# A change to a kernel

A Trainium2 kernel in Tile for eight cores. Each change is traced through the code before it is run; then its result is given, and at the end why.

## The inputs

From the reference program:

~~~python
D_MODEL = 1024
BATCH = 1
SEQ = 2048
DEPTH = 1
GDN_HEADS = 8
GDN_HEAD_DIM = 128
GDN_WIDTH = GDN_HEADS * GDN_HEAD_DIM
GDN_CONV = 4
CHUNK = 64
CONV_WIDTH = 1024
SHORT_CONV = 3
MIX_WIDTH = GDN_WIDTH + CONV_WIDTH
EPS = 1e-6
PROJ_SPLITS = (
    3 * GDN_WIDTH,
    GDN_WIDTH,
    GDN_HEADS,
    GDN_HEADS,
    CONV_WIDTH,
    CONV_WIDTH,
    CONV_WIDTH,
    CONV_WIDTH,
)
PROJ_WIDTH = sum(PROJ_SPLITS)
kernel_name = "hybrid_gdn_shortconv_block"
_drawn_inputs = setup_float32
def setup_float32(seed: int = 0) -> dict:
    key = jax.random.key(0)
    ks = jax.random.split(key, 12)
    f32 = jnp.float32
    x = jax.random.normal(ks[0], (BATCH, SEQ, D_MODEL), f32)
    norm_in_w = 1.0 + 0.02 * jax.random.normal(ks[1], (DEPTH, D_MODEL), f32)
    w_in = jax.random.normal(ks[2], (DEPTH, D_MODEL, PROJ_WIDTH), f32) * D_MODEL ** -0.5
    conv_qkv_w = jax.random.normal(ks[3], (DEPTH, GDN_CONV, 3 * GDN_WIDTH), f32) * GDN_CONV ** -0.5
    A_log = jnp.log(jax.random.uniform(ks[4], (DEPTH, GDN_HEADS), f32, minval=1.0, maxval=16.0))
    dt = jnp.exp(jax.random.uniform(ks[5], (DEPTH, GDN_HEADS), f32,
                                    minval=math.log(1e-3), maxval=math.log(1e-1)))
    dt_bias = dt + jnp.log(-jnp.expm1(-dt))
    gdn_norm_w = 1.0 + 0.02 * jax.random.normal(ks[6], (DEPTH, GDN_HEAD_DIM), f32)
    conv_w = jax.random.normal(ks[7], (DEPTH, SHORT_CONV, CONV_WIDTH), f32) * SHORT_CONV ** -0.5
    conv_b = 0.01 * jax.random.normal(ks[8], (DEPTH, CONV_WIDTH), f32)
    w_out = jax.random.normal(ks[9], (DEPTH, MIX_WIDTH, D_MODEL), f32) * MIX_WIDTH ** -0.5
    final_norm_w = 1.0 + 0.02 * jax.random.normal(ks[10], (D_MODEL,), f32)
    return {"x": x, "norm_in_w": norm_in_w, "w_in": w_in, "conv_qkv_w": conv_qkv_w,
            "A_log": A_log, "dt_bias": dt_bias, "gdn_norm_w": gdn_norm_w,
            "conv_w": conv_w, "conv_b": conv_b, "w_out": w_out,
            "final_norm_w": final_norm_w}
def setup_float32(seed=0):
    import zlib
    import numpy as np
    out = dict(_drawn_inputs(seed))
    spreads = {}
    factors = {'norm_in_w': 2.811, 'gdn_norm_w': 7.763, 'conv_b': 8.0, 'final_norm_w': 2.923}
    for name, (base, spread) in spreads.items():
        noise = np.random.default_rng([zlib.crc32(name.encode()), seed]).standard_normal(out[name].shape)
        drawn = base * np.exp(spread * noise) if base else spread * noise
        out[name] = jnp.asarray(drawn.astype(out[name].dtype))
    for name, factor in factors.items():
        out[name] = (out[name] * factor).astype(out[name].dtype)
    return out
def setup_inputs():
    return {k: jnp.asarray(v).astype(jnp.bfloat16) for k, v in setup_float32(0).items()}
~~~

## The kernel

This version passes the check below.

~~~python
from concourse import mybir
import concourse.bass as bass
BF = mybir.dt.bfloat16
F32 = mybir.dt.float32
I32 = mybir.dt.int32
AF = mybir.ActivationFunctionType
OP = mybir.AluOpType
GROUPS = [list(range(8))]
EPS = 1e-6
def input_shard_spec():
    return {}
def bc(ap, axis, n):
    u = ap.unsqueeze(axis)
    shp = list(u.shape)
    shp[axis] = n
    return u.to_broadcast(shp)
def kernel(tc, ins, outs):
    nc = tc.nc
    out = outs[0]
    x = ins["x"][0]
    w_in = ins["w_in"][0].rearrange("(k p) c -> p k c", p=128)
    w_out = ins["w_out"][0].rearrange("(k p) c -> p k c", p=128)
    cq = ins["conv_qkv_w"][0]
    cw = ins["conv_w"][0]
    pid = nc.sync.partition_id()
    from contextlib import ExitStack
    with ExitStack() as es:
        cst = es.enter_context(tc.sbuf_pool(name="cst", bufs=1))
        big = es.enter_context(tc.sbuf_pool(name="big", bufs=4))
        wk = es.enter_context(tc.sbuf_pool(name="wk", bufs=2))
        ps = es.enter_context(tc.psum_pool(name="ps", bufs=2))
        def mm(o, l, r, start=True, stop=True, **kw):
            return nc.tensor.matmul(o, lhsT=l, rhs=r, start=start, stop=stop, **kw)
        warm = cst.tile([128, 1], F32, name="warm")
        nc.vector.memset(warm[:], 0.0)
        nc.scalar.activation(out=warm[:], in_=warm[:], func=AF.Exp)
        xt = [wk.tile([128, 1024], BF, tag="yt", name="xt0", bufs=1), wk.tile([128, 1024], BF, tag="oz", name="xt1", bufs=1)]
        def loadx(h):
            nc.sync.dma_start(out=xt[h][:], in_=x.rearrange("(s q) d -> s q d", s=4)[2 * h:2 * h + 2, bass.ds(pid * 64, 64), :])
        loadx(0)
        loadx(1)
        COLS = [0, 1024, 2048, 3072, 6160, 5136, 4112, 7184]
        W = [cst.tile([128, 8, 128], BF, name=f"w{i}") for i in range(8)]
        def loadw(i):
            return nc.sync.dma_start(out=W[i][:], in_=w_in[:, :, bass.ds(pid * 128 + COLS[i], 128)])
        loadw(1)
        loadw(0)
        prm = cst.tile([32, 128], BF, name="prm")
        nc.vector.memset(prm[:], 0.0)
        prn = cst.tile([32, 128], BF, name="prn")
        nc.vector.memset(prn[:], 0.0)
        nc.scalar.dma_start(out=prn[0:8, :], in_=ins["norm_in_w"][0].rearrange("(k p) -> k p", p=128))
        nc.scalar.dma_start(out=prn[8:9, :], in_=ins["gdn_norm_w"][:, :])
        wab = cst.tile([128, 8, 16], BF, name="wab")
        nc.scalar.dma_start(out=wab[:], in_=w_in[:, :, 4096:4112])
        dtb = cst.tile([128, 8], BF, name="dtb")
        nc.scalar.dma_start(out=dtb[:], in_=ins["dt_bias"][:, :].to_broadcast([128, 8]))
        alg = cst.tile([128, 8], BF, name="alg")
        nc.scalar.dma_start(out=alg[:], in_=ins["A_log"][:, :].to_broadcast([128, 8]))
        def order(inst, dep, sync=True):
            tc.add_manual_dep(inst.ins, dep.ins.name, mybir.DependencyInfo(mybir.DependencyClass.Sync if sync else mybir.DependencyClass.NoSync, mybir.DependencyReason.DATA), reason="order")
        ET = mybir.EngineType
        man = ExitStack()
        man.enter_context(tc.manual_schedule(engines={ET.PE, ET.DVE, ET.Activation}))
        ji = cst.tile([128, 128], I32, name="ji")
        ii = cst.tile([128, 128], I32, name="ii")
        nc.gpsimd.iota(ji[:], [[0, 128]], base=0, channel_multiplier=1)
        nc.gpsimd.iota(ii[:], [[1, 128]], base=0, channel_multiplier=0)
        xi = cst.tile([128, 128], I32, name="xi")
        nc.vector.tensor_tensor(out=xi[:], in0=ji[:], in1=ii[:], op=OP.bitwise_xor)
        pairi = cst.tile([128, 128], I32, name="pairi")
        identf = cst.tile([128, 128], F32, name="identf")
        nc.vector.tensor_tensor(out=identf[:], in0=ji[:], in1=ii[:], op=OP.is_equal)
        ident = cst.tile([128, 128], BF, name="ident")
        nc.vector.tensor_copy(out=ident[:], in_=identf[:])
        uincl = cst.tile([128, 128], F32, name="uincl")
        nc.vector.tensor_tensor(out=uincl[:], in0=ji[:], in1=ii[:], op=OP.is_le)
        lstr = cst.tile([128, 128], F32, name="lstr")
        nc.vector.tensor_tensor(out=lstr[:], in0=ji[:], in1=ii[:], op=OP.is_gt)
        negm = cst.tile([128, 128], BF, name="negm")
        nc.vector.tensor_scalar(out=negm[:], in0=lstr[:], scalar1=-1e30, scalar2=None, op0=OP.mult)
        ustr = cst.tile([128, 128], F32, name="ustr")
        nc.vector.tensor_tensor(out=ustr[:], in0=ji[:], in1=ii[:], op=OP.is_lt)
        xu = cst.tile([128, 128], F32, name="xu")
        nc.vector.tensor_tensor(out=xu[:], in0=xi[:], in1=ustr[:], op=OP.mult)
        onef = cst.tile([128, 128], F32, name="onef")
        nc.vector.memset(onef[:], 1.0)
        oneb = cst.tile([128, 1], BF, name="oneb")
        nc.vector.memset(oneb[:], 1.0)
        nh = cst.tile([128, 8], F32, name="nh")
        nc.vector.memset(nh[:], -0.5)
        pair = cst.tile([128, 128], F32, name="pair")
        nc.vector.tensor_single_scalar(out=pairi[:], in_=xi[:], scalar=63, op=OP.bitwise_and)
        pair_inst = nc.vector.tensor_scalar(out=pair[:], in0=pairi[:], scalar1=0.0, scalar2=None, op0=OP.is_equal)
        oh = cst.tile([128, 16], BF, name="oh")
        ohi = cst.tile([128, 16], I32, name="ohi")
        nc.vector.tensor_single_scalar(out=ohi[:], in_=xi[:, 0:16], scalar=15, op=OP.bitwise_and)
        nc.vector.tensor_scalar(out=oh[:], in0=ohi[:], scalar1=0.0, scalar2=None, op0=OP.is_equal)
        gv3 = cst.tile([128, 112], F32, name="gv3")
        nc.vector.memset(gv3[:], 0.0)
        pn = ps.tile([128, 32], BF, tag="g", name="pn")
        nc.tensor.transpose(pn[:], prn[:], ident[0:32, 0:32])
        nw = cst.tile([128, 16], F32, name="nw")
        gnw = nw[:, 8:9]
        ss = cst.tile([128, 2], F32, name="ss")
        rstd = cst.tile([128, 2], F32, name="rstd")
        mine = [cst.tile([128, 2, 8, 64], BF, name=f"mine{h}") for h in range(2)]
        ev = [big.tile([128, 8, 8, 64], BF, tag="big", name=f"ev{s}") for s in range(4)]
        junk = cst.tile([128, 1024], BF, name="junk")
        pg = ps.tile([128, 2, 16], F32, tag="o", bufs=1, name="pg")
        mine_inst = []
        def gather(s, dep=None):
            if dep is not None:
                m = mine[s // 2][0:1, s % 2, 0, 0:1]
                order(nc.gpsimd.tensor_copy(out=m, in_=m), dep)
            with tc.collective(replica_groups=GROUPS, shared_outs=[ev[s][:]], sems=1, stream=f"ag{s}") as cc:
                (recv,) = cc.sems
                inc = cc.remote_dma_broadcast_einops(ev[s][:].rearrange("p r k t -> p r (k t)"), mine[s // 2][:, s % 2].rearrange("p k t -> p (k t)"), remote_sem=recv, repeat="R p f -> S p R f")
                cc.wait_inc(recv, inc, acquire=[ev[s][:]])
        pt = [None, None]
        def square(h):
            nc.scalar.activation(out=junk[:], in_=xt[h][:], func=AF.Square, accum_out=ss[:, h:h + 1])
        def rms(h):
            nc.vector.tensor_scalar(out=ss[:, h:h + 1], in0=ss[:, h:h + 1], scalar1=1.0 / 1024, scalar2=EPS, op0=OP.mult, op1=OP.add)
            return nc.gpsimd.tensor_tensor(out=rstd[:, h:h + 1], in0=ss[:, h:h + 1], in1=nh[:, 0:1], op=OP.pow)
        xs = [wk.tile([128, 1024], BF, tag="yo", name="xs0", bufs=1), junk]
        def scale(h):
            nc.vector.tensor_scalar(out=xs[h][:], in0=xt[h][:], scalar1=rstd[:, h:h + 1], scalar2=None, op0=OP.mult)
            pt[h] = ps.tile([128, 8, 128], BF, tag="g", name=f"pt{h}")
            for kb in range(8):
                nc.tensor.transpose(pt[h][:, kb, :], xs[h][:, kb * 128:(kb + 1) * 128], ident[:])
        def norm(h, s):
            mine_inst.append(nc.vector.tensor_tensor(out=mine[h][:, s], in0=pt[h][:, :, s * 64:s * 64 + 64], in1=bc(nw[:, 0:8], 2, 64), op=OP.mult))
        square(0)
        square(1)
        negA = cst.tile([128, 8], F32, name="negA")
        nc.scalar.activation(out=negA[:], in_=alg[:], func=AF.Exp)
        nc.scalar.activation(out=warm[:], in_=warm[:], func=AF.Softplus)
        rms(0)
        scale(0)
        rsi = rms(1)
        nc.vector.tensor_copy(out=nw[:], in_=pn[:, 0:16])
        scale(1)
        norm(0, 0)
        gather(0)
        norm(0, 1)
        norm(1, 0)
        norm(1, 1)
        for h in range(2):
            for kb in range(8):
                for s in range(2):
                    mm(pg[s * 64:s * 64 + 64, h, :], mine[h][:, s, kb, :], wab[:, kb, :], start=(kb == 0), stop=(kb == 7))
        E = []
        for l in range(1, 7):
            t = cst.tile([128, 4, 128], BF, name=f"E{l}")
            order(nc.gpsimd.tensor_copy(out=t[:], in_=bc(ident[:], 1, 4)), rsi, False)
            E.append(t)
        pre = cst.tile([128, 2, 8], F32, name="pre")
        gsend = cst.tile([128, 8, 2, 2], F32, name="gsend")
        gall = cst.tile([128, 8, 2, 2], F32, name="gall")
        nc.vector.tensor_tensor(out=pre[:], in0=pg[:, :, 8:16], in1=bc(dtb[:], 1, 2), op=OP.add)
        nc.scalar.activation(out=pre[:], in_=pre[:], func=AF.Softplus)
        nc.vector.tensor_copy(out=gsend[:, :, :, 0].rearrange("p s h -> p h s"), in_=pg[:, :, 0:8])
        gi = nc.vector.scalar_tensor_tensor(out=gsend[:, :, :, 1].rearrange("p s h -> p h s"), in0=pre[:], scalar=-1.0, in1=bc(negA[:], 1, 2), op0=OP.mult, op1=OP.mult)
        with tc.collective(replica_groups=GROUPS, shared_outs=[gall[:]], sems=1, stream="gate") as cc:
            (recv,) = cc.sems
            inc = cc.remote_dma_broadcast_einops(gall[:].rearrange("p r h k -> p r (h k)"), gsend[:].rearrange("p r h k -> p r (h k)"), remote_sem=recv, rearrange="R P S F -> S P R F")
            cc.wait_inc(recv, inc, acquire=[gall[:]])
        gather(1, gi)
        order(loadw(2), gi)
        nc.sync.dma_start(out=prm[8:20, :], in_=cq[:, :].rearrange("j (b c) -> j b c", b=3)[:, :, bass.ds(pid * 128, 128)])
        nc.sync.dma_start(out=prm[20:23, :], in_=cw[:, bass.ds(pid * 128, 128)])
        nc.sync.dma_start(out=prm[23:24, :], in_=ins["conv_b"][:, bass.ds(pid * 128, 128)])
        loadw(3)
        for i in range(4, 8):
            loadw(i)
        def late_loads(dep):
            fnw2 = cst.tile([128, 512], BF, name="fnw2")
            xr = [cst.tile([128, 512], BF, name=f"xr{q}") for q in range(4)]
            wo = cst.tile([128, 16, 1024], BF, name="wo")
            for i in (2, 3, 0, 1):
                order(nc.sync.dma_start(out=wo[:, 4 * i:4 * i + 4, :], in_=w_out[:, 4 * i:4 * i + 4, :]), dep)
            for hf in range(2):
                pr, sl = slice(hf * 64, hf * 64 + 64), slice(hf * 512, hf * 512 + 512)
                order(nc.sync.dma_start(out=fnw2[pr, :], in_=ins["final_norm_w"][sl].unsqueeze(0).to_broadcast([64, 512])), dep)
                for q in range(4):
                    order(nc.sync.dma_start(out=xr[q][pr, :], in_=x[bass.ds(pid * 64 + q * 512, 64), sl]), dep)
            return fnw2, xr, wo
        gl = []
        for l in range(8):
            t = cst.tile([128, 128], BF, name=f"gge{l}")
            nc.vector.tensor_scalar(out=t[:], in0=xu[:], scalar1=float(2 ** l), scalar2=None, op0=OP.is_ge)
            gl.append(t)
        msk = []
        for l in range(7):
            t = cst.tile([128, 128], BF, name=f"msk{l}")
            nc.vector.tensor_tensor(out=t[:], in0=gl[l][:], in1=gl[l + 1][:], op=OP.subtract)
            msk.append(t)
        beta = cst.tile([128, 16], F32, name="beta")
        gv = gv3[:, 0:16]
        DT = cst.tile([128, 16, 128], BF, name="DT")
        EGB = cst.tile([128, 16, 128], BF, name="EGB")
        eg3 = cst.tile([128, 3, 16], F32, name="eg3")
        gc = cst.tile([128, 16], F32, name="gc")
        exps = []
        def genG():
            pgp = ps.tile([128, 2, 2, 4, 2], F32, tag="g", name="pgp")
            for h in range(2):
                for s in range(2):
                    for e in range(2):
                        q = slice(s * 64, s * 64 + 64)
                        mm(pgp[e * 64:e * 64 + 64, h, s], identf[:, q], gall[:, e::2, h, :])
            for o in (0, 64, 96):
                nc.vector.tensor_copy(out=gv3[:, o:o + 16].rearrange("p (h s m) -> p h s m", h=2, s=2), in_=pgp[:, :, :, :, 1])
            nc.scalar.activation(out=beta[:].rearrange("p (h s m) -> p h s m", h=2, s=2), in_=pgp[:, :, :, :, 0], func=AF.Tanh, scale=0.5)
            yield
            pgT = ps.tile([112, 128], F32, tag="g", name="pgT")
            mm(pgT[:], gv3[:], uincl[:])
            pgc = ps.tile([128, 3, 16], F32, tag="g", name="pgc")
            mm(pgc[:, 0, :], uincl[:], gv)
            mm(pgc[:, 1, :], lstr[:], gv)
            mm(pgc[:, 2, :], onef[:], gv)
            gT = cst.tile([112, 128], BF, name="gT")
            gr = cst.tile([112, 128], F32, name="gr")
            nc.vector.tensor_copy(out=gT[:], in_=pgT[:])
            nc.vector.tensor_tensor(out=gr[64:112], in0=pgT[64:112], in1=gT[64:112], op=OP.subtract)
            nc.vector.tensor_copy(out=gT[64:112], in_=gr[64:112])
            nc.vector.tensor_tensor(out=gT[96:112], in0=gr[96:112], in1=gT[96:112], op=OP.subtract)
            nc.vector.tensor_scalar(out=gc[:], in0=pgc[:, 0, :], scalar1=-1.0, scalar2=None, op0=OP.mult)
            exps.append(nc.scalar.activation(out=eg3[:], in_=pgc[:], func=AF.Exp))
            yield
            for sb in range(4):
                cs = slice(sb * 4, sb * 4 + 4)
                pe = ps.tile([128, 4, 128], F32, tag="g", name="pe")
                pm = ps.tile([128, 4, 128], F32, tag=["lev", "levtr", "S", "o"][sb], bufs=1, name="pm")
                for n in range(4):
                    c = sb * 4 + n
                    mm(pe[:, n, :], oh[0:112, c:c + 1].to_broadcast([112, 128]), gT[:])
                exps.append(nc.scalar.activation(out=EGB[:, cs, :], in_=pe[:], func=AF.Exp))
                for n in range(4):
                    c = sb * 4 + n
                    mm(pm[:, n, :], oh[0:112, c:c + 1].to_broadcast([112, 128]), gT[:], start=True, stop=False)
                    mm(pm[:, n, :], ident[:], negm[:], start=False, stop=True)
                    exps.append(nc.scalar.activation(out=DT[:, c, :], in_=pm[:, n, :], func=AF.Exp, bias=gc[:, c:c + 1]))
                if sb == 0:
                    nc.vector.tensor_scalar(out=beta[:], in0=beta[:], scalar1=0.5, scalar2=0.5, op0=OP.mult, op1=OP.add)
                yield
        def silu(out, in_):
            act = nc.scalar.activation(out=out, in_=in_, func=AF.Silu)
            for e in exps:
                order(act, e, False)
        Sf = cst.tile([128, 128], F32, name="Sf")
        mixo = [cst.tile([128, 8, 64], BF, name=f"mixo{q}") for q in range(4)]
        mixc = [cst.tile([128, 8, 64], BF, name=f"mixc{q}") for q in range(4)]
        allo = [cst.tile([128, 8, 64], BF, name=f"allo{q}") for q in range(4)]
        allc = [cst.tile([128, 8, 64], BF, name=f"allc{q}") for q in range(4)]
        def mixslice(m, sb):
            return m[sb][:].rearrange("p s t -> p (s t)")
        proj_last = [None]
        pp = ps.tile([128, 32], BF, tag="g", name="pp")
        nc.tensor.transpose(pp[:], prm[:], ident[0:32, 0:32])
        par_t = cst.tile([128, 32], F32, name="par_t")
        nc.vector.tensor_copy(out=par_t[:], in_=pp[:])
        def cqw(b, j):
            return par_t[:, 8 + j * 3 + b:9 + j * 3 + b]
        def cww(j):
            return par_t[:, 20 + j:21 + j]
        cbb = par_t[:, 23:24]
        def proj(blk, sb, res):
            p = ps.tile([128, 512], F32, tag="proj", name="pj")
            res.append(p)
            for kb in range(8):
                proj_last[0] = mm(p[:], W[blk][:, kb, :], ev[sb][:, :, kb, :], start=(kb == 0), stop=(kb == 7))
                if kb % 2 == 1:
                    yield
        prevP = [None, None, None]
        prevC = [None]
        Sb_prev = [None]
        st = [dict() for _ in range(4)]
        def genA(sb):
            d = st[sb]
            kq = d["kq"] = wk.tile([128, 4, 2, 128], BF, name="kq")
            kT = d["kT"] = wk.tile([128, 4, 128], BF, name="kT")
            vT = d["vT"] = wk.tile([128, 4, 128], BF, name="vT", bufs=1)
            dst = [kq[:, :, 1, :], kT[:], vT[:]]
            for b in (1, 0, 2):
                r = []
                yield from proj(b, sb, r)
                P = wk.tile([128, 515], BF, name=f"P{b}")
                if sb == 0:
                    nc.gpsimd.memset(P[:, 0:3], 0.0)
                else:
                    nc.gpsimd.tensor_copy(out=P[:, 0:3], in_=prevP[b][:, 512:515])
                prevP[b] = P
                if sb == 0 and b == 1:
                    nc.vector.tensor_copy(out=P[:, 3:515], in_=r[0][:])
                else:
                    nc.scalar.activation(out=P[:, 3:515], in_=r[0][:], func=AF.Copy)
                t = [wk.tile([128, 512], BF, name=f"t{j}") for j in range(4)]
                for j in range(4):
                    nc.vector.tensor_scalar(out=t[j][:], in0=P[:, j:j + 512], scalar1=cqw(b, j), scalar2=None, op0=OP.mult)
                    if j % 2 == 1:
                        yield
                nc.vector.tensor_tensor(out=t[0][:], in0=t[0][:], in1=t[1][:], op=OP.add)
                nc.vector.tensor_tensor(out=t[2][:], in0=t[2][:], in1=t[3][:], op=OP.add)
                yield
                nc.vector.tensor_tensor(out=t[0][:], in0=t[0][:], in1=t[2][:], op=OP.add)
                silu(dst[b], t[0][:].rearrange("p (n t) -> p n t", n=4))
                yield
        def genZ(sb):
            r = []
            yield from proj(3, sb, r)
            sz = st[sb]["sz"] = wk.tile([128, 512], BF, name="sz")
            silu(sz[:], r[0][:])
            yield
        def par(t, l, odd):
            b = 2 ** l
            return t.rearrange("p n (m e b) -> p n m e b", e=2, b=b)[:, :, :, odd, :]
        def genB(sb):
            d = st[sb]
            kq, kT, vT = d["kq"], d["kT"], d["vT"]
            cs = slice(sb * 4, sb * 4 + 4)
            qT = kq[:, :, 1, :]
            k2 = wk.tile([128, 4, 128], BF, tag="sq", name="k2")
            q2 = wk.tile([128, 4, 128], BF, tag="sq", name="q2")
            nc.scalar.activation(out=k2[:], in_=kT[:], func=AF.Square)
            nc.gpsimd.tensor_tensor(out=q2[:], in0=qT, in1=qT, op=OP.mult)
            qd = wk.tile([128, 4, 128], BF, name="qd")
            nc.gpsimd.tensor_tensor(out=qd[:], in0=qT, in1=EGB[:, cs, :], op=OP.mult)
            yield
            pss = ps.tile([128, 8], F32, tag="g", name="pss")
            for n in range(4):
                mm(pss[:, n:n + 1], k2[:, n, :], oneb[:])
                mm(pss[:, 4 + n:5 + n], q2[:, n, :], oneb[:])
            sq = wk.tile([128, 4], F32, name="sqq")
            nc.vector.tensor_scalar(out=sq[:], in0=pss[:, 4:8], scalar1=EPS, scalar2=128.0 * 128.0 * EPS, op0=OP.add, op1=OP.mult)
            sk = wk.tile([128, 4], F32, name="sk")
            nc.vector.tensor_scalar(out=sk[:], in0=pss[:, 0:4], scalar1=EPS, scalar2=None, op0=OP.add)
            rk = wk.tile([128, 4], F32, name="rk")
            nc.gpsimd.tensor_tensor(out=rk[:], in0=sk[:], in1=nh[:, 0:4], op=OP.pow)
            vk = wk.tile([128, 4, 2, 128], BF, name="vk")
            UAK = wk.tile([128, 4, 3, 128], BF, name="UAK")
            yield
            rc = wk.tile([128, 4], F32, name="rc")
            nc.vector.reciprocal(out=rc[:], in_=sk[:])
            cn = wk.tile([128, 4], F32, name="cn")
            cnb = wk.tile([128, 4], BF, name="cnb")
            ce = wk.tile([128, 4], F32, name="ce")
            cv = wk.tile([128, 4], F32, name="cv")
            nc.vector.scalar_tensor_tensor(out=cnb[:], in0=rc[:], scalar=-1.0, in1=beta[:, cs], op0=OP.mult, op1=OP.mult)
            pcb = ps.tile([128, 4, 128], F32, tag="g", name="pcb")
            for n in range(4):
                mm(pcb[:, n, :], cnb[:, n:n + 1].to_broadcast([128, 128]), ident[:])
            nc.vector.scalar_tensor_tensor(out=cn[:], in0=rc[:], scalar=-1.0, in1=beta[:, cs], op0=OP.mult, op1=OP.mult)
            nc.vector.tensor_tensor(out=ce[:], in0=cn[:], in1=eg3[:, 0, cs], op=OP.mult)
            yield
            nc.vector.tensor_tensor(out=kq[:, :, 0, :], in0=pcb[:], in1=kT[:], op=OP.mult)
            nc.vector.tensor_tensor(out=cv[:], in0=rk[:], in1=beta[:, cs], op=OP.mult)
            yield
            for n2 in range(2):
                pkk = ps.tile([128, 2, 2, 128], F32, tag="g", name="pkk")
                for m in range(2):
                    n = n2 * 2 + m
                    mm(pkk[:, m], kT[:, n, :], kq[:, n])
                nc.vector.tensor_tensor(out=UAK[:, n2 * 2:n2 * 2 + 2, 0:2, :], in0=pkk[:], in1=bc(DT[:, sb * 4 + n2 * 2:sb * 4 + n2 * 2 + 2, :], 2, 2), op=OP.mult)
                yield
            Um = [wk.tile([128, 4, 128], BF, name=f"Um{l}", bufs=1) for l in range(7)]
            R = wk.tile([128, 4, 128], BF, name="R")
            T = wk.tile([128, 4, 128], BF, name="T")
            nc.vector.tensor_tensor(out=Um[0][:], in0=UAK[:, :, 0, :], in1=bc(msk[0][:], 1, 4), op=OP.mult)
            nc.vector.tensor_tensor(out=R[:], in0=Um[0][:], in1=bc(ident[:], 1, 4), op=OP.add)
            for l in range(1, 7):
                nc.gpsimd.tensor_tensor(out=Um[l][:], in0=UAK[:, :, 0, :], in1=bc(msk[l][:], 1, 4), op=OP.mult)
            yield
            nc.vector.transpose(out=T[:].rearrange("p a b -> p (a b)"), in_=R[:].rearrange("p a b -> p (a b)"))
            ptk = ps.tile([128, 2, 4, 128], BF, tag="g", name="ptk")
            for n in range(4):
                nc.tensor.transpose(ptk[:, 0, n, :], kT[:, n, :], ident[:])
                nc.tensor.transpose(ptk[:, 1, n, :], vT[:, n, :], ident[:])
            yield
            for n in range(4):
                nc.scalar.activation(out=UAK[:, n, 2, :], in_=ptk[:, 0, n, :], func=AF.Copy, scale=eg3[:, 1, sb * 4 + n:sb * 4 + n + 1])
                nc.scalar.activation(out=vk[:, n, 1, :], in_=ptk[:, 0, n, :], func=AF.Copy, scale=ce[:, n:n + 1])
                nc.scalar.activation(out=vk[:, n, 0, :], in_=ptk[:, 1, n, :], func=AF.Copy, scale=cv[:, n:n + 1])
                if n % 2 == 1:
                    yield
            for l in range(1, 7):
                b = 2 ** l
                nb = 64 // b
                Et = E[l - 1]
                pe_ = ps.tile([128, 4, nb, b], F32, tag="lev", bufs=1, name="pe_")
                for n in range(4):
                    mm(pe_[:, n], Um[l][:, n, :], par(T[:], l, 0)[:, n])
                idb = bc(ident[:].rearrange("p (m e b) -> p m e b", e=2, b=b)[:, :, 0, :], 1, 4)
                nc.vector.tensor_tensor(out=par(Et[:], l, 0), in0=pe_[:], in1=idb, op=OP.add)
                yield
                ptr = ps.tile([128, 2, 4, nb, b], F32, tag="levtr", bufs=1, name="ptr")
                for n in range(4):
                    if l < 6:
                        mm(ptr[:, 1, n], R[:, n, :], par(Et[:], l, 0)[:, n])
                for n in range(4):
                    mm(ptr[:, 0, n], Et[:, n, :], par(R[:], l, 1)[:, n])
                if l < 6:
                    nc.scalar.activation(out=par(T[:], l, 0).rearrange("p n m b -> p (n m) b"), in_=ptr[:, 1].rearrange("p n m b -> p (n m) b"), func=AF.Copy)
                nc.scalar.activation(out=par(R[:], l, 1).rearrange("p n m b -> p (n m) b"), in_=ptr[:, 0].rearrange("p n m b -> p (n m) b"), func=AF.Copy)
                yield
            uw = wk.tile([128, 4, 2, 128], BF, name="uw")
            for n2 in range(2):
                puw = ps.tile([128, 2, 2, 128], F32, tag="g", name="puw")
                for m in range(2):
                    n = n2 * 2 + m
                    mm(puw[:, m], R[:, n, :], vk[:, n])
                nc.scalar.activation(out=uw[:, n2 * 2:n2 * 2 + 2], in_=puw[:], func=AF.Copy)
                yield
            QP = wk.tile([128, 4, 128], BF, name="QP")
            MT = wk.tile([128, 4, 128], BF, name="MT")
            for n2 in range(2):
                pqm = ps.tile([128, 2, 2, 128], F32, tag="g", name="pqm")
                s2 = slice(n2 * 2, n2 * 2 + 2)
                for m in range(2):
                    n = n2 * 2 + m
                    mm(pqm[:, m], uw[:, n, 1, :], UAK[:, n, 1:3, :])
                nc.vector.tensor_tensor(out=QP[:, s2, :], in0=pqm[:, :, 0, :], in1=qd[:, s2, :], op=OP.add)
                nc.scalar.activation(out=MT[:, s2, :], in_=pqm[:, :, 1, :], func=AF.Copy)
                yield
            d.update(sq=sq, UAK=UAK, uw=uw, QP=QP, MT=MT)
        def genC(sb):
            d = st[sb]
            UAK, uw, QP, MT = d["UAK"], d["uw"], d["QP"], d["MT"]
            po = ps.tile([128, 4, 128], F32, tag="o", bufs=1, name="po")
            for n in range(4):
                c = sb * 4 + n
                Sb = Sb_prev[0]
                if c < 15:
                    pS = ps.tile([128, 128], F32, tag="S", bufs=1, name="pS")
                    mm(pS[:], UAK[:, n, 2, :], uw[:, n, 0, :], start=True, stop=(c == 0))
                    Sn = wk.tile([128, 128], BF, name="Sn")
                    if c == 0:
                        nc.vector.tensor_copy(out=Sn[:], in_=pS[:])
                        nc.vector.tensor_copy(out=Sf[:], in_=pS[:])
                    else:
                        mm(pS[:], MT[:, n, :], Sb[:], start=False, stop=True)
                        nc.vector.scalar_tensor_tensor(out=Sn[:], in0=Sf[:], scalar=eg3[:, 2, c:c + 1], in1=pS[:], op0=OP.mult, op1=OP.add)
                        nc.vector.scalar_tensor_tensor(out=Sf[:], in0=Sf[:], scalar=eg3[:, 2, c:c + 1], in1=pS[:], op0=OP.mult, op1=OP.add)
                    Sb_prev[0] = Sn
                mm(po[:, n, :], uw[:, n, 0, :], UAK[:, n, 1, :], start=True, stop=(c == 0))
                if c > 0:
                    mm(po[:, n, :], Sb[:], QP[:, n, :], start=False, stop=True)
                yield
            sz = d["sz"]
            o2 = wk.tile([128, 4, 128], BF, tag="sq", name="o2")
            nc.scalar.activation(out=o2[:], in_=po[:], func=AF.Square)
            oz = wk.tile([128, 512], BF, name="oz", bufs=1)
            nc.vector.scalar_tensor_tensor(out=oz[:], in0=po[:].rearrange("p a b -> p (a b)"), scalar=gnw, in1=sz[:], op0=OP.mult, op1=OP.mult)
            yield
            pso = ps.tile([128, 8], F32, tag="g", name="pso")
            for n in range(4):
                mm(pso[:, n:n + 1], o2[:, n, :], oneb[:])
            mo = wk.tile([128, 4], F32, name="mo")
            nc.vector.tensor_tensor(out=mo[:], in0=pso[:, 0:4], in1=d["sq"][:], op=OP.add)
            yield
            ro = wk.tile([128, 4], F32, name="ro")
            nc.gpsimd.tensor_tensor(out=ro[:], in0=mo[:], in1=nh[:, 0:4], op=OP.pow)
            rob = wk.tile([128, 4], BF, name="rob")
            nc.vector.tensor_scalar(out=rob[:], in0=ro[:], scalar1=float(128.0 ** 0.5), scalar2=None, op0=OP.mult)
            yield
            pro = ps.tile([128, 512], F32, tag="g", name="pro")
            for n in range(4):
                mm(pro[:, n * 128:n * 128 + 128], rob[:, n:n + 1].to_broadcast([128, 128]), ident[:])
            nc.vector.tensor_tensor(out=mixslice(mixo, sb), in0=pro[:], in1=oz[:], op=OP.mult)
            yield
            a2a(allo[sb], mixo[sb], f"ao{sb}")
        def genD(sb):
            r = []
            yield from proj(4, sb, r)
            hc = wk.tile([128, 512], BF, name="hc", bufs=1)
            nc.scalar.activation(out=hc[:], in_=r[0][:], func=AF.Copy)
            yield from proj(5, sb, r)
            C = wk.tile([128, 514], BF, name="C")
            if sb == 0:
                nc.gpsimd.memset(C[:, 0:2], 0.0)
            else:
                nc.gpsimd.tensor_copy(out=C[:, 0:2], in_=prevC[0][:, 512:514])
            prevC[0] = C
            nc.vector.tensor_tensor(out=C[:, 2:514], in0=r[1][:], in1=hc[:], op=OP.mult)
            yield
            t = [wk.tile([128, 512], BF, name=f"ct{j}", tag=f"t{j}") for j in range(3)]
            nc.vector.tensor_scalar(out=t[0][:], in0=C[:, 0:512], scalar1=cww(0), scalar2=cbb, op0=OP.mult, op1=OP.add)
            nc.vector.tensor_scalar(out=t[1][:], in0=C[:, 1:513], scalar1=cww(1), scalar2=None, op0=OP.mult)
            yield
            nc.vector.tensor_scalar(out=t[2][:], in0=C[:, 2:514], scalar1=cww(2), scalar2=None, op0=OP.mult)
            nc.vector.tensor_tensor(out=t[0][:], in0=t[0][:], in1=t[1][:], op=OP.add)
            yield
            nc.vector.tensor_tensor(out=t[0][:], in0=t[0][:], in1=t[2][:], op=OP.add)
            yield from proj(6, sb, r)
            y = wk.tile([128, 512], BF, name="y", bufs=1)
            nc.vector.tensor_tensor(out=y[:], in0=r[2][:], in1=t[0][:], op=OP.mult)
            yield from proj(7, sb, r)
            szc = wk.tile([128, 512], BF, name="szc", bufs=1)
            silu(szc[:], r[3][:])
            nc.vector.tensor_tensor(out=mixslice(mixc, sb), in0=y[:], in1=szc[:], op=OP.mult)
            yield
            a2a(allc[sb], mixc[sb], f"ac{sb}")
        def a2a(dst, src, name):
            with tc.collective(replica_groups=GROUPS, shared_outs=[dst[:]], sems=1, stream=name) as cc:
                (recv,) = cc.sems
                inc = cc.remote_dma_broadcast_einops(dst[:], src[:], remote_sem=recv, rearrange="R P S F -> S P R F")
                cc.wait_inc(recv, inc, acquire=[dst[:]])
        def send_out(og, yo, name):
            with tc.collective(replica_groups=GROUPS, shared_outs=[og[:]], sems=1, stream=name) as cc:
                (recv,) = cc.sems
                inc = cc.remote_dma_broadcast_einops(og[:], yo, remote_sem=recv, repeat="R p f -> S p R f")
                cc.wait_inc(recv, inc, acquire=[og[:]])
        def rms_scale(total_ap):
            s2 = wk.tile([128, 1], F32, name="s2")
            nc.vector.tensor_scalar(out=s2[:], in0=total_ap, scalar1=1.0 / 1024, scalar2=EPS, op0=OP.mult, op1=OP.add)
            s3 = wk.tile([128, 1], F32, name="s3")
            nc.gpsimd.tensor_tensor(out=s3[:], in0=s2[:], in1=nh[:, 0:1], op=OP.pow)
            return s3
        def genO(q):
            p = ps.tile([128, 512], F32, tag="proj", name="pout")
            for src, base in ((allc[q], 8), (allo[q], 0)):
                for r in range(8):
                    for hf in range(2):
                        mm(p[hf * 64:hf * 64 + 64, :], src[:, r, :], wo[:, base + r, hf * 512:hf * 512 + 512], start=(base == 8 and r == 0), stop=(base == 0 and r == 7))
                    if r % 2 == 1:
                        yield
            yt = wk.tile([128, 512], F32, tag="yt", name="yt2", bufs=1)
            nc.vector.tensor_tensor(out=yt[:], in0=p[:], in1=xr[q][:], op=OP.add)
            s1 = wk.tile([128, 1], F32, name="s1")
            nc.scalar.activation(out=junk[:, 0:512], in_=yt[:], func=AF.Square, accum_out=s1[:])
            yield
            pt1 = ps.tile([128, 1], F32, tag="g", name="pt1")
            mm(pt1[:], pair[:], s1[:])
            s3 = rms_scale(pt1[:])
            yield
            yo = wk.tile([128, 512], BF, tag="yo", name="yo2", bufs=1)
            nc.vector.scalar_tensor_tensor(out=yo[:], in0=yt[:], scalar=s3[:], in1=fnw2[:], op0=OP.mult, op1=OP.mult)
            og = big.tile([128, 8, 512], BF, tag="big", name=f"ogq{q}")
            send_out(og, yo[:], f"ogq{q}")
            for hf in range(2):
                nc.sync.dma_start(out=out[0, q * 512:q * 512 + 512, hf * 512:hf * 512 + 512].rearrange("(r p) d -> p r d", p=64), in_=og[hf * 64:hf * 64 + 64, :, :])
            yield
        def run(*gens):
            live = [[g, 0, n] for g, n in gens]
            while live:
                live.sort(key=lambda e: (e[1] + 0.5) / e[2])
                e = live[0]
                try:
                    next(e[0])
                    e[1] += 1
                except StopIteration:
                    live.remove(e)
        def seq(*gs):
            for g in gs:
                yield from g
        nA, nZ, nB, nC, nD, nO, nG = 27, 5, 26, 8, 23, 11, 5
        g, a = genG(), genA(0)
        for who in "gagagagagg":
            next(g if who == "g" else a, None)
        for _ in a:
            pass
        man.close()
        gather(2, proj_last[0])
        fnw2, xr, wo = late_loads(proj_last[0])
        gather(3, proj_last[0])
        run((genB(0), nB), (seq(genA(1), genZ(0), genD(0)), nA + nZ + nD))
        run((genB(1), nB), (genC(0), nC), (seq(genA(2), genZ(1), genD(1)), nA + nZ + nD))
        run((genB(2), nB), (genC(1), nC), (seq(genA(3), genO(0), genZ(2), genD(2)), nA + nZ + nD + nO))
        run((genB(3), nB), (genC(2), nC), (seq(genO(1), genZ(3), genD(3)), nZ + nD + nO))
        run((genC(3), nC), (genO(2), nO))
        run((genO(3), nO))
~~~

## The check

Each version is built for the chip and then run in the instruction-level simulator with its race detector on. The run must end, and the outputs must be finite and agree with the reference within bounds. A version can fail by a data race, a semaphore race, a deadlock, NaN or inf, wrong values, a read of memory that it has not written, or a refusal by the build. The simulator fills memory that was never written with NaN and refuses most reads of bytes that still belong to an earlier tile. Tile gives a tile its slot at its first write; tiles of one tag take their slots in the order in which the code first writes them, while other ready work may be reordered; a deadlock over slots is found when the kernel is built.

## Change 1, to the kernel above

~~~diff
--- before.py
+++ after.py
@@ -51,6 +51,9 @@
         nc.vector.memset(prn[:], 0.0)
         nc.scalar.dma_start(out=prn[0:8, :], in_=ins["norm_in_w"][0].rearrange("(k p) -> k p", p=128))
         nc.scalar.dma_start(out=prn[8:9, :], in_=ins["gdn_norm_w"][:, :])
+        nc.sync.dma_start(out=prm[8:20, :], in_=cq[:, :].rearrange("j (b c) -> j b c", b=3)[:, :, bass.ds(pid * 128, 128)])
+        nc.sync.dma_start(out=prm[20:23, :], in_=cw[:, bass.ds(pid * 128, 128)])
+        nc.sync.dma_start(out=prm[23:24, :], in_=ins["conv_b"][:, bass.ds(pid * 128, 128)])
         wab = cst.tile([128, 8, 16], BF, name="wab")
         nc.scalar.dma_start(out=wab[:], in_=w_in[:, :, 4096:4112])
         dtb = cst.tile([128, 8], BF, name="dtb")
@@ -168,9 +171,6 @@
             cc.wait_inc(recv, inc, acquire=[gall[:]])
         gather(1, gi)
         order(loadw(2), gi)
-        nc.sync.dma_start(out=prm[8:20, :], in_=cq[:, :].rearrange("j (b c) -> j b c", b=3)[:, :, bass.ds(pid * 128, 128)])
-        nc.sync.dma_start(out=prm[20:23, :], in_=cw[:, bass.ds(pid * 128, 128)])
-        nc.sync.dma_start(out=prm[23:24, :], in_=ins["conv_b"][:, bass.ds(pid * 128, 128)])
         loadw(3)
         for i in range(4, 8):
             loadw(i)
@@ -203,6 +203,7 @@
         eg3 = cst.tile([128, 3, 16], F32, name="eg3")
         gc = cst.tile([128, 16], F32, name="gc")
         exps = []
+        par_t = cst.tile([128, 32], F32, name="par_t")
         def genG():
             pgp = ps.tile([128, 2, 2, 4, 2], F32, tag="g", name="pgp")
             for h in range(2):
@@ -220,6 +221,9 @@
             mm(pgc[:, 0, :], uincl[:], gv)
             mm(pgc[:, 1, :], lstr[:], gv)
             mm(pgc[:, 2, :], onef[:], gv)
+            pp = ps.tile([128, 32], BF, tag="lev", bufs=1, name="pp")
+            nc.tensor.transpose(pp[:], prm[:], ident[0:32, 0:32])
+            nc.vector.tensor_copy(out=par_t[:], in_=pp[:])
             gT = cst.tile([112, 128], BF, name="gT")
             gr = cst.tile([112, 128], F32, name="gr")
             nc.vector.tensor_copy(out=gT[:], in_=pgT[:])
@@ -236,11 +240,13 @@
                 for n in range(4):
                     c = sb * 4 + n
                     mm(pe[:, n, :], oh[0:112, c:c + 1].to_broadcast([112, 128]), gT[:])
-                exps.append(nc.scalar.activation(out=EGB[:, cs, :], in_=pe[:], func=AF.Exp))
                 for n in range(4):
                     c = sb * 4 + n
                     mm(pm[:, n, :], oh[0:112, c:c + 1].to_broadcast([112, 128]), gT[:], start=True, stop=False)
                     mm(pm[:, n, :], ident[:], negm[:], start=False, stop=True)
+                exps.append(nc.scalar.activation(out=EGB[:, cs, :], in_=pe[:], func=AF.Exp))
+                for n in range(4):
+                    c = sb * 4 + n
                     exps.append(nc.scalar.activation(out=DT[:, c, :], in_=pm[:, n, :], func=AF.Exp, bias=gc[:, c:c + 1]))
                 if sb == 0:
                     nc.vector.tensor_scalar(out=beta[:], in0=beta[:], scalar1=0.5, scalar2=0.5, op0=OP.mult, op1=OP.add)
@@ -257,10 +263,6 @@
         def mixslice(m, sb):
             return m[sb][:].rearrange("p s t -> p (s t)")
         proj_last = [None]
-        pp = ps.tile([128, 32], BF, tag="g", name="pp")
-        nc.tensor.transpose(pp[:], prm[:], ident[0:32, 0:32])
-        par_t = cst.tile([128, 32], F32, name="par_t")
-        nc.vector.tensor_copy(out=par_t[:], in_=pp[:])
         def cqw(b, j):
             return par_t[:, 8 + j * 3 + b:9 + j * 3 + b]
         def cww(j):
@@ -556,7 +558,7 @@
                 yield from g
         nA, nZ, nB, nC, nD, nO, nG = 27, 5, 26, 8, 23, 11, 5
         g, a = genG(), genA(0)
-        for who in "gagagagagg":
+        for who in "gaggaggaga":
             next(g if who == "g" else a, None)
         for _ in a:
             pass
~~~

### Trace

1. Hunks in order.
 - Hunk 1 puts the three `prm` DMAs on the sync queue, after `loadw(0)` and the two `prn` DMAs. They write rows 8-19, 20-22 and 23.
 - Hunk 2 removes the same three lines from after `order(loadw(2), gi)`.
 - Hunk 3 creates `par_t` (SBUF, [128,32] F32) ahead of `genG`.
 - Hunk 4 puts `pp`, its transpose and the `par_t` copy in `genG`'s second part; `pp` moves from tag `g` to tag `lev`, bufs=1.
 - Hunk 5 issues the EGB Exp after all eight `pm` matmuls of a trip, and the four DT Exps after that.
 - Hunk 6 drops the old `pp` and `par_t` block.
 - Hunk 7 changes the drive string to "gaggaggaga".

2. The `prm` DMAs: does the zero fill still come first? `prm = cst.tile([32, 128], BF, name="prm")` and `nc.vector.memset(prm[:], 0.0)` stand above the insertion point, so the overlap gives a write-after-write dependency from DVE to each DMA. The three destination row sets are disjoint, and 0-7 and 24-31 keep zeros. `cq`, `cw` and `pid` are defined at the top. The memset waits on no later sync transfer, so no cycle arises. Moving the DMAs ahead removes no wait: only `loadw(2)` carried the dependency on `gi`, and it still does. Closed.

3. `par_t` readers: `cqw`, `cww` and `cbb` slice it. Is any read traced before the copy? The string's letters are g,a,g,g,a,g,g,a,g,a. The second g writes `par_t`. `genA(0)` first uses `cqw` after its whole first projection; `proj` yields at kb 1, 3, 5 and 7, so the four a steps only reach the fourth yield. The first `cqw` runs in `for _ in a`, after every g step. `genD` reads later still. The transposed values are unchanged: [32,128] in, `ident[0:32, 0:32]`, [128,32] BF out. Closed by `nc.vector.tensor_copy(out=par_t[:], in_=pp[:])` in g step 2.

4. Does six g steps finish `genG`? It yields after the tanh, after `eg3`, and once for each of four sb: six yields. The sixth step executes sb=3 in full. So all 16 DT slices, all EGB slices and all 21 `exps` entries (1 + 4×5) exist before the first `silu`, whose NoSync edges therefore point back to earlier ACT instructions. Closed.

5. PSUM slots. Banks: `g` 2, `proj` 2, `o`, `lev`, `levtr`, `S` 1 each, eight in all; `pp` adds no tag. First writes on `lev`: `pp`, then `pm` of sb=0, then `pe_`. Could `pm` wait for ever? Its slot is freed by the `par_t` copy on DVE, which needs only the transpose, earlier on PE. On DVE the copy precedes the `gT` copy, which `pe` needs; the chain transpose, copy, `gT`, `pe`, `pm` runs one way. Tag `g` now runs `pn`, `pt0`, `pt1`, `pgp`, `pgT`, `pgc`, `pe`. `pgc` takes the bank of `pgp`, freed by the three DVE copies and the tanh, all traced in g step 1. sb=0's `pe` takes that of `pgT`, freed by the DVE copy and the subtract. No cycle.

6. The reordered Exps. sb=0: four `pe` matmuls, eight `pm` matmuls, then EGB, then DT. sb=1's `pe` waits for `pgc`, freed by `gc` and `eg3`; sb=2's `pe` waits for sb=0's EGB, which needs only matmuls already issued. sb=3's `pm` uses `o`, freed from `pg` by the `pre` add and `gsend` copy before the gate collective. No loop of waits appears under the manual PE, DVE and ACT order.

7. Accumulation in `pm`: does n=1's start destroy n=0? The Trainium skill's PSUM page says `first_mm` clears the written bits over the bank, not the data. Each n's pair closes before the next starts, so n=0's sum is complete and stays readable. `pp` as a bf16 transpose in that bank leaves no bit that matters, as every `pm` group begins with start=True. ACT now reads the bank only after all its writes, and Tile orders same-bank accesses by two engines within a tile. DT indices still use `c = sb * 4 + n`, reassigned in the second loop.

8. PE interleave: a's four pieces need `ev[0]`, `W[1]` and a `proj` bank, none produced by `genG`. g's matmuls need `gall`, DVE and ACT results, none of which reads a's first projection, whose evacuation comes after all g steps. `proj_last` is still set by the last block before `gather(2, ...)`.

9. Nothing found fails. The riskiest new access is `pp` sharing the single `lev` bank with sb=0's `pm`; the `par_t` copy, traced before `gT`, releases it ahead of any `pm` write. The forecast is a pass.

Verdict before the run: it passes the check (chance of passing: 92 in 100).

### Result

The version passed the check.

## Why change 1 passed

A near version deadlocked:

~~~text
concourse.bass_interp.DeadlockException: Deadlock detected!
Tile ogq0_1576 (needed by I-1578, InstRemoteDMABroadcastHostgenTriggerAnt from kernel.py::512) is waiting for a slot of tag 'big' of pool 'big' (bufs=4); all of that tag's slots are held by ev0_185, ev1_186, ev2_187, ev3_188.
Tile pp_377 (needed by I-378, InstMatmult from kernel.py::225) is waiting for a slot of tag 'g' of pool 'ps' (bufs=2); all of that tag's slots are held by pgT_371, pgc_373.
If the tiles on a line above must be live at the same time, raise bufs= for their tag or give some of them another tag.
[cut]
~~~

From that version to this one:

~~~diff
--- before.py
+++ after.py
@@ -222,5 +222,5 @@
             mm(pgc[:, 1, :], lstr[:], gv)
             mm(pgc[:, 2, :], onef[:], gv)
-            pp = ps.tile([128, 32], BF, tag="g", name="pp")
+            pp = ps.tile([128, 32], BF, tag="lev", bufs=1, name="pp")
             nc.tensor.transpose(pp[:], prm[:], ident[0:32, 0:32])
             nc.vector.tensor_copy(out=par_t[:], in_=pp[:])
@@ -559,5 +559,5 @@
         nA, nZ, nB, nC, nD, nO, nG = 27, 5, 26, 8, 23, 11, 5
         g, a = genG(), genA(0)
-        for who in "gaggaggaaa":
+        for who in "gaggaggaga":
             next(g if who == "g" else a, None)
         for _ in a:
~~~

The place that could most easily break is the PSUM slot for `pp` inside `genG`. It is traced after `pgT` and `pgc` and before `nc.vector.tensor_copy(out=gT[:], in_=pgT[:])`. The line that keeps it right is `pp = ps.tile([128, 32], BF, tag="lev", bufs=1, name="pp")`.

The near version had `tag="g"` there. Its other differing line, the drive string, does not make this deadlock: the two strings agree in their first eight letters, and `pp` comes in the second g step. Its five g letters would separately have left sb=3 of `genG` unwritten. Its message says `pp_377` waits for a slot of tag `g`, bufs=2, with both slots held by `pgT_371` and `pgc_373`. Neither can be freed first. `pgT` is released by the `gT` copy and the `gr` subtract, and `pgc` by `gc` and the `eg3` Exp; on DVE, the `gT` copy, the subtract and `gc` are traced after the `par_t` copy. DVE is in `manual_schedule`, so it keeps code order, and the `par_t` copy needs the transpose into `pp`. The wait closes on itself. The line about `ogq0` and tag `big` is likely a consequence, as the later projections that read the `ev` tiles stand behind the stalled transpose on PE.

With `lev`, nothing earlier holds the bank: `pp` is that tag's first tile. The transpose runs, `par_t` is copied, and sb=0's `pm` takes the bank afterwards. The check states that a tile gets its slot at its first write, and the message names the two tiles that held both slots. Tile releases a tile only after all of its accesses.

The trace in hindsight. The forecast was right. Step 5 decided it: the `g` order `pgp`, `pgT`, `pgc`, `pe`, the `lev` order `pp`, `pm`, `pe_`, and eight banks all recount correctly. It saw that the `par_t` copy precedes the `gT` copy on DVE, the order that made the near version deadlock. It did not state that a `g` slot for `pp` would close a cycle. Steps 3 and 4 also recount: four a steps, six g steps, 21 `exps`. The result settles the slot doubts of steps 5 and 6 for the build and the `par_t` reads of step 3 for the simulator; a chip was not run.

To carry over. When a block that writes a PSUM tile is moved into a manually ordered sequence, list the live tiles of its tag at that point and check that their last readers stand before the moved block's own reader on the same engine. If all slots of the tag are held and every holder has a reader after it on that same manually ordered engine, no slot of that tag can come free.
